# A change to a kernel

A Trainium2 kernel in Tile. Each change is traced through the code before it is run; then its result is given, and at the end why.

## The inputs

From the reference program:

~~~python
D_MODEL = 1024
BATCH = 1
SEQ = 1024
DEPTH = 2
DEC_BATCH = 8
DEC_SEQ = 1
PAST_LEN = 8192
PAGE_SIZE = 128
N_A_LAYERS = DEPTH // 2
N_B_LAYERS = DEPTH - N_A_LAYERS
A_HEADS = 8
A_DK = D_MODEL // A_HEADS
A_DV = D_MODEL // A_HEADS
A_CHUNK = 64
B_HEAD_DIM = 64
B_HEADS = D_MODEL // B_HEAD_DIM
B_KV_HEADS = 4
B_GROUP = B_HEADS // B_KV_HEADS
WINDOW = 128
BLOCK = 128
ATTN_SCALE = 1.0 / math.sqrt(B_HEAD_DIM)
N_BUCKETS = 32
MAX_DISTANCE = 128
D_FF = 4 * D_MODEL
EPS = 1e-6
NEG = -1e30
kernel_name = 'yoco_hgrn2_swa_sink_decoder'
_drawn_inputs = setup_inputs
def setup_inputs(seed: int = 0) -> dict:
    key = jax.random.key(seed)
    ks = jax.random.split(key, 24)
    f32 = jnp.float32
    d = D_MODEL
    w_buf = min(WINDOW, PAST_LEN)
    def nrm(k, shape, scale):
        return jax.random.normal(k, shape, f32) * scale
    a_in_cols = 2 * A_HEADS * A_DK + 2 * A_HEADS * A_DV
    return {
        'x_prompt': nrm(ks[0], (BATCH, SEQ, d), 1.0),
        'x_sample': nrm(ks[1], (DEC_BATCH, DEC_SEQ, d), 1.0),
        'state_hgrn': nrm(ks[2], (N_A_LAYERS, DEC_BATCH, A_HEADS, A_DK, A_DV), 0.3),
        'cache_k_win': nrm(ks[3], (DEC_BATCH, w_buf, B_KV_HEADS, B_HEAD_DIM), 1.0),
        'cache_v_win': nrm(ks[4], (DEC_BATCH, w_buf, B_KV_HEADS, B_HEAD_DIM), 1.0),
        'w_a_in': nrm(ks[5], (N_A_LAYERS, d, a_in_cols), d ** -0.5),
        'a_lb': nrm(ks[6], (N_A_LAYERS + 1, A_HEADS * A_DK), 0.5),
        'a_gnorm': 1.0 + nrm(ks[7], (N_A_LAYERS, A_DV), 0.02),
        'w_a_out': nrm(ks[8], (N_A_LAYERS, A_HEADS * A_DV, d), (A_HEADS * A_DV) ** -0.5),
        'g_mix': 1.0 + nrm(ks[9], (DEPTH, d), 0.02),
        'g_mlp': 1.0 + nrm(ks[10], (DEPTH, d), 0.02),
        'g_kv': 1.0 + nrm(ks[11], (d,), 0.02),
        'w_kv': nrm(ks[12], (d, 2 * B_KV_HEADS * B_HEAD_DIM), d ** -0.5),
        'w_b_q': nrm(ks[13], (N_B_LAYERS, d, B_HEADS * B_HEAD_DIM), d ** -0.5),
        'b_sink': nrm(ks[14], (N_B_LAYERS, B_HEADS), 0.5),
        'w_b_out': nrm(ks[15], (N_B_LAYERS, B_HEADS * B_HEAD_DIM, d), (B_HEADS * B_HEAD_DIM) ** -0.5),
        'rel_bias': nrm(ks[16], (N_BUCKETS, B_HEADS), 0.5),
        'w_up': nrm(ks[17], (DEPTH, d, D_FF), d ** -0.5),
        'w_down': nrm(ks[18], (DEPTH, D_FF, d), D_FF ** -0.5),
        'g_final': 1.0 + nrm(ks[19], (d,), 0.02),
    }
def setup_inputs(seed=0):
    import zlib
    import numpy as np
    out = dict(_drawn_inputs(seed))
    spreads = {}
    factors = {'a_gnorm': 4.24, 'g_kv': 22.423, 'b_sink': 8.0, 'g_final': 23.147, 'g_mlp': 3.61}
    for name, (base, spread) in spreads.items():
        noise = np.random.default_rng([zlib.crc32(name.encode()), seed]).standard_normal(out[name].shape)
        drawn = base * np.exp(spread * noise) if base else spread * noise
        out[name] = jnp.asarray(drawn.astype(out[name].dtype))
    for name, factor in factors.items():
        out[name] = (out[name] * factor).astype(out[name].dtype)
    return out
~~~

## The kernel

This version passes the check below. Parts that the changes do not touch are left out, as marked.

~~~python
from contextlib import ExitStack
import concourse.bass as bass
import concourse.tile as tile
from concourse import mybir
from concourse._compat import with_exitstack
from concourse.masks import make_identity
F32 = mybir.dt.float32
F32R = mybir.dt.float32r
U32 = mybir.dt.uint32
AF = mybir.ActivationFunctionType
ALU = mybir.AluOpType
PSUM = bass.MemoryType.PSUM
DRAM = bass.MemoryType.DRAM
P = 128
D = 1024
SEQ = 1024
NS = 8
T = SEQ + NS
NK = D // P
NCH = 3
CH = T // NCH
H = 8
HB = 16
KV = 4
DFF = 4096
FG = 4
# ... lines 27 to 32 stand in the diff
@with_exitstack
def trunk(ctx: ExitStack, tc: tile.TileContext, x_prompt, x_sample, state_hgrn, cache_k, cache_v,
          w_a_in, a_lb, a_gnorm, w_a_out, g_mix, g_mlp, g_kv, w_kv, w_b_q, b_sink, w_b_out,
          rel_bias, w_up, w_down, g_final, picks,
          y_prompt, y_sample, st_prompt, st_sample, kc_prompt, vc_prompt, kc_sample, vc_sample):
    nc = tc.nc
    V, S, G, PE, SY = nc.vector, nc.scalar, nc.gpsimd, nc.tensor, nc.sync
    cp = ctx.enter_context(tc.tile_pool(name="const", bufs=1))
    ap = ctx.enter_context(tc.tile_pool(name="act", bufs=NA))
    wp = ctx.enter_context(tc.tile_pool(name="wts", bufs=2))
    pp = ctx.enter_context(tc.tile_pool(name="psum", bufs=8, space=PSUM))
    dp = ctx.enter_context(tc.tile_pool(name="dram", bufs=1, space=DRAM))
    n_tile = [0]
    def uid(name):
        n_tile[0] += 1
        return f"{name}_{n_tile[0]}"
    def A(dt=F32, name="a"):
        return ap.tile([P, T], dt, tag="a", name=uid(name))
    def ps():
        return pp.tile([P, 512], F32, tag="ps", name=uid("ps"))
    CS = [slice(c * CH, (c + 1) * CH) for c in range(NCH)]
    FC = [slice(0, 384), slice(384, 768), slice(768, T)]
    HALF = (slice(0, 512), slice(512, 1024))
    def f32(t):
        return t.bitcast(F32)
    def blk(i):
        return slice(i * P, (i + 1) * P)
    setup = A(F32, "setup")
    rows, rel = setup[:57, :P], setup[:33, P:P + HB + 2 * P + 1]
    rbn = setup[:33, 480:480 + P].rearrange("p (i b h) -> p i b h", i=2, h=HB // 2)
    for r0, src in ((0, g_mix), (16, g_mlp), (32, a_lb)):
        S.dma_start(out=rows[r0:r0 + 16], in_=src.rearrange("l (k p) -> (l k) p", p=P))
    S.dma_start(out=rows[48:56], in_=g_kv.rearrange("(k p) -> k p", p=P))
    S.dma_start(out=rows[56:57], in_=a_gnorm)
    S.dma_start(out=rel[:32, :HB], in_=rel_bias)
    S.dma_start(out=rel[32:33, :HB], in_=b_sink)
    S.dma_start(out=rel[:, HB:], in_=picks)
    xin = {}
    def load_x(i):
        xin[i] = t = A(F32, "xin")
        if i < NBLK:
            SY.dma_start(out=t[:, :D], in_=x_prompt[0, blk(i), :])
        else:
            SY.dma_start(out=t[:NS, :D], in_=x_sample[:, 0, :])
# ... lines 77 to 82 left out
    V.memset(ones_d, 1.0 / D)
    eps_t = cp.tile([P, 1], F32, name="eps_t")
    V.memset(eps_t, EPS)
    o = ps()
    PE.transpose(out=o[:, :57], in_=rows, identity=ident[:57, :57])
    cols = cp.tile([P, 57], F32, name="cols")
    V.tensor_copy(out=cols, in_=o[:, :57])
    gm0, gm1, gl0, gl1, a0, a1, gkv = (cols[:, i * NK:(i + 1) * NK] for i in range(7))
# ... lines 91 to 94 left out
    for i in range(2):
        V.tensor_scalar(out=rbn[:, i], in0=rel[:, i * HG:(i + 1) * HG].unsqueeze(1).broadcast_to([33, NS, HG]),
                        scalar1=-1.0, scalar2=None, op0=ALU.mult)
    V.tensor_scalar(out=rel[:, :HB], in0=rel[:, :HB], scalar1=-1.0, scalar2=None, op0=ALU.mult)
    o = ps()
    for i in range(2):
        PE.matmul(o[:64, i * (P + 1):(i + 1) * (P + 1)], lhsT=rbn[:, i].rearrange("p b h -> p (b h)"),
                  rhs=rel[:, HB:HB + P + 1], start=True, stop=True)
    PE.matmul(o[:, 2 * P + 2:2 * P + 2 + HB], lhsT=rel[:, HB + P + 1:], rhs=rel[:, :HB], start=True, stop=True)
    bias_s = cp.tile([64, 2, P + 1], F32, name="bias_s")
    V.tensor_copy(out=bias_s, in_=o[:64, :2 * P + 2].rearrange("p (i c) -> p i c", i=2))
    nsk = cp.tile([P, HB], F32, name="nsk")
    V.tensor_copy(out=nsk, in_=o[:, 2 * P + 2:2 * P + 2 + HB])
    vrow = cp.tile([HB, 384], F32, name="vrow")
    V.memset(vrow, BIG)
    o = ps()
    PE.matmul(o[:HB, :P], lhsT=rel[:, :HB], rhs=rel[:, HB:HB + P], start=True, stop=True)
    V.tensor_copy(out=vrow[:, P:2 * P], in_=o[:HB, :P])
    scr = dp.tile([HB, P * 384], F32, name="scr")
    scr_t = scr[:, :P * 383].rearrange("h (r c) -> r h c", c=383)
    def toeplitz(g):
# ... lines 116 to 143 stand in the diff
        for i in (1, 0, 2):
            w_in_spec(i * D + h * P)
        if 1 <= h < H - 1:
            w_in_spec(3 * D + (h - 1) * P)
    w_in_spec(3 * D + (H - 2) * P)
# ... lines 149 to 159 stand in the diff
    b_order = ["k0", "v0", 0, 1, 2, 3, "k1", "v1", 4, 5, 6, 7]
    for e in b_order:
        if isinstance(e, str):
            specs.append(dict(src=w_kv, k0=0, nk=NK, c0=(0 if e[0] == "k" else 2 * P) + int(e[1]) * P, ncols=P, g=gkv))
        else:
            specs.append(dict(src=w_b_q[0], k0=0, nk=NK, c0=e * P, ncols=P, g=gm1))
    for k0 in (0, NK // 2):
        for m in range(NK // 2):
            specs.append(dict(src=w_b_out[0], k0=k0, nk=NK // 2, c0=m * 2 * P, ncols=2 * P))
    mlp_specs(1)
    taken, R = [0], None
    def want_raw(n):
        while len(raws) < min(n, len(specs)):
            raws.append(load_raw(**specs[len(raws)]))
# ... lines 174 to 190 stand in the diff
        for step in side[j:]:
            step()
    def job(xs, evac, w=None, col=0, cuts=CS, late=None):
        st = {}
        def step(k, i):
# ... lines 196 to 206 stand in the diff
                    evac(st["o"])
                else:
                    late.append(lambda: evac(st["o"]))
        n = len(xs)
        return [lambda k=k, i=i: step(k, i) for k in range(n) for i in range(3)]
    def split(t):
        h = A(F32R, "h")
        S.activation(out=h, in_=t, func=AF.Copy)
        l = A(F32R, "l")
        V.tensor_tensor(out=l, in0=t, in1=f32(h), op=ALU.subtract)
        return h, l
    def newton(dst, s_ps, r0, tmp):
        V.tensor_tensor(out=tmp, in0=r0, in1=r0, op=ALU.mult)
        V.scalar_tensor_tensor(out=tmp, in0=s_ps, scalar=EPS, in1=tmp, op0=ALU.add, op1=ALU.mult)
        V.tensor_scalar(out=tmp, in0=tmp, scalar1=-0.5, scalar2=1.5, op0=ALU.mult, op1=ALU.add)
        V.tensor_tensor(out=dst, in0=r0, in1=tmp, op=ALU.mult)
    def rstd(dst, parts, n, r0, tmp):
        o = ps()[:, :n]
        for i, t in enumerate(parts):
            PE.matmul(o, lhsT=ones_d, rhs=t, start=(i == 0), stop=(i == len(parts) - 1))
        S.activation(out=r0, in_=o, func=AF.Ln, bias=eps_t)
        S.activation(out=r0, in_=r0, func=AF.Exp, scale=-0.5)
        newton(dst, o, r0, tmp)
    class Stats:
        def __init__(self, eng):
            self.sum, self.last, self.eng = None, None, eng
        def add(self, t, last=False):
            sq = A(F32, "sq")
            S.activation(out=sq, in_=t, func=AF.Square)
            if last:
                self.last = sq
            elif self.sum is None:
                self.sum = sq
            else:
                self.eng.tensor_tensor(out=self.sum, in0=self.sum, in1=sq, op=ALU.add)
        def rstd(self):
            r0, R, tmp = A(F32, "r0"), A(F32, "R"), A(F32, "tmp")
            for cs in CS:
                rstd(R[:, cs], [t[:, cs] for t in (self.sum, self.last) if t is not None], CH, r0[:, cs], tmp[:, cs])
            return R
    want_raw(1)
    for i in range(NBLK // 2, NBLK):
        load_x(i)
    want_raw(2)
    xs = [(A(F32R, "h"), A(F32R, "l")) for _ in range(NK)]
    total, sq0 = A(F32, "total"), []
    for n, part in enumerate((2, 0, 1)):
        want_w(max(0, n - 1))
        for k in range(NK):
            o = ps()
            if part < 2:
                cs = HALF[part]
                for j in range(4):
                    PE.transpose(out=o[:, blk(j)], in_=xin[part * 4 + j][:, blk(k)], identity=ident)
            else:
                cs = slice(SEQ, T)
                PE.transpose(out=o[:, :NS], in_=xin[NBLK][:NS, blk(k)], identity=ident[:NS, :NS])
            o = o[:, :cs.stop - cs.start]
            S.activation(out=xs[k][0][:, cs], in_=o, func=AF.Copy)
# ... lines 266 to 275 left out
    V.tensor_tensor(out=am, in0=a0, in1=a1, op=ALU.max)
    V.tensor_tensor(out=a0, in0=a0, in1=am, op=ALU.subtract)
    V.tensor_tensor(out=a1, in0=a1, in1=am, op=ALU.subtract)
    S.activation(out=a0, in_=a0, func=AF.Exp)
    S.activation(out=a1, in_=a1, func=AF.Exp)
    V.tensor_tensor(out=a1, in0=a0, in1=a1, op=ALU.add)
    V.reciprocal(out=a1, in_=a1)
    lb = cp.tile([P, NK], F32, name="lb")
    V.tensor_tensor(out=lb, in0=a0, in1=a1, op=ALU.mult)
    oml = cp.tile([P, NK], F32, name="oml")
    V.tensor_scalar(out=oml, in0=lb, scalar1=-1.0, scalar2=1.0, op0=ALU.mult, op1=ALU.add)
    stats = Stats(V)
    stats.sum = total
    def opening(dense, late):
        nonlocal R
        mix(dense, [])
        R = stats.rstd()
        for f in late:
            f()
    hctx = ExitStack()
    hp = hctx.enter_context(tc.tile_pool(name="hgrn", bufs=2))
# ... lines 297 to 305 left out
    G.affine_select(out=tri_f, in_=tri_f, pattern=[[1, P]], base=0, channel_multiplier=-1,
                    compare_op=ALU.is_ge, fill=0.0)
# ... lines 308 to 319 left out
    def scaled(name, then):
        def evac(o):
# ... lines 322 to 326 left out
    def head_jobs(h, late=None):
# ... lines 328 to 375 left out
    def head_core(hd):
        h = hd.h
        st = {}
        def turned(src, key, half):
            def f():
                if half == 0:
                    st[key] = A(F32, key)
                o = ps()
                for j in range(4):
                    PE.transpose(out=o[:, blk(j)], in_=getattr(hd, src)[:, blk(half * 4 + j)], identity=ident)
                S.activation(out=st[key][:, HALF[half]], in_=o, func=AF.Copy)
# ... lines 387 to 402 left out
        def inner(half):
            def f():
                o = ps()
                a = o.rearrange("p (j t) -> p j t", t=P)
                for j in range(4):
                    jj = half * 4 + j
                    c0, c1, c2 = jj * P, jj * P + 64, (jj + 1) * P
                    PE.matmul(a[0:64, j, 0:64], lhsT=hd.ka[:, c0:c1], rhs=hd.qa[:, c0:c1], start=True, stop=True)
                    PE.matmul(a[64:128, j, 64:128], lhsT=hd.ka[:, c1:c2], rhs=hd.qa[:, c1:c2], start=True, stop=True)
                    PE.matmul(a[0:64, j, 64:128], lhsT=hd.ko[:, jj, :], rhs=hd.qo[:, jj, :], start=True, stop=True)
                m = attm[half]
                V.copy_predicated(m[0:64], tri[0:64].unsqueeze(1).broadcast_to([64, 4, P]), a[0:64])
                V.copy_predicated(m[64:128, :, 64:128], tri[64:128, 64:128].unsqueeze(1).broadcast_to([64, 4, 64]),
                                  a[64:128, :, 64:128])
            return f
        def states(half):
            def f():
                if half == 0:
                    st["s"] = A(F32, "st")
                    st["fin"] = hp.tile([P, P], F32, tag="sfin", name=uid("sfin"))
                s = st["s"]
                o = ps()
                for j in range(4):
                    jj = half * 4 + j
                    PE.matmul(o[:, blk(j)], lhsT=st["ksT"][:, blk(jj)], rhs=st["vT"][:, blk(jj)], start=True, stop=True)
                for j in range(4):
                    jj = half * 4 + j
                    if jj == 0:
                        V.tensor_copy(out=s[:, blk(1)], in_=o[:, blk(j)])
                    else:
                        V.scalar_tensor_tensor(out=st["fin"] if jj == NBLK - 1 else s[:, blk(jj + 1)], in0=s[:, blk(jj)],
                                               scalar=hd.dec[:, jj:jj + 1], in1=o[:, blk(j)], op0=ALU.mult, op1=ALU.add)
                if half:
                    G.dma_start(out=st_prompt[0, 0, h], in_=st["fin"])
# ... lines 437 to 449 left out
            def f():
                if half == 0:
                    hd.o = A(F32, "o")
                o = ps()
                for j in range(4):
                    jj = half * 4 + j
                    PE.matmul(o[:, blk(j)], lhsT=attm[half][:, j, :], rhs=st["vT"][:, blk(jj)], start=True, stop=(jj == 0))
                    if jj:
                        PE.matmul(o[:, blk(j)], lhsT=hd.qi[:, blk(jj)], rhs=st["s"][:, blk(jj)], start=False, stop=True)
                normed(hd.o[:, HALF[half]], o, P, 4)
# ... lines 460 to 471 left out
    def gate_job(hd):
# ... lines 473 to 476 left out
        return job(xs, scaled("g", got_g))
    def gate_steps(hd):
        def f(half):
            o = ps()
            if half < 2:
                cs = HALF[half]
                for j in range(4):
                    PE.transpose(out=o[:, blk(j)], in_=hd.o[:, blk(half * 4 + j)], identity=ident)
            else:
                cs = slice(SEQ, T)
                PE.transpose(out=o[:, :NS], in_=hd.so, identity=ident[:NS, :NS])
            V.tensor_tensor(out=hd.g[:, cs], in0=o[:, :cs.stop - cs.start], in1=hd.g[:, cs], op=ALU.mult)
        return [lambda i=i: f(i) for i in range(3)]
    heads = []
    for h in range(H):
        late = [] if h == 0 else None
        hd, dense = head_jobs(h, late)
        if h == 0:
            opening(dense[:6 * NK], late)
            dense = dense[6 * NK:]
        side = (gate_steps(heads[h - 2]) if h > 1 else []) + (head_core(heads[h - 1]) if h else [])
        mix(dense, side)
        heads.append(hd)
        if 1 <= h < H - 1:
            mix(gate_job(heads[h - 1]), [])
    og = []
    def split_g(h):
        og.append(split(heads[h].g))
    mix(gate_job(heads[H - 2]) + gate_job(heads[H - 1]),
        head_core(heads[H - 1]) + [lambda h=h: split_g(h) for h in range(4)] + gate_steps(heads[H - 2]))
    for f in gate_steps(heads[H - 1]):
        f()
    for h in range(4, H):
        split_g(h)
    hctx.close()
    def out_proj(ins):
        nonlocal xs, stats
        new, st = [], Stats(G)
        def evac(m):
            def f(o):
                t = A(F32, "y")
                G.tensor_tensor(out=t, in0=f32(xs[m][0]), in1=f32(xs[m][1]), op=ALU.add)
                for c, cs in enumerate(CS):
                    V.tensor_tensor(out=t[:, cs], in0=o[c], in1=t[:, cs], op=ALU.add)
                new.append(split(t))
                st.add(t, last=(m == NK - 1))
            return f
        for m in range(NK):
            mix(job(ins, evac(m)), [])
        xs, stats = new, st
# ... lines 527 to 539 stand in the diff
                r, h, l = A(F32, "r"), A(F32R, "h"), A(F32R, "l")
                for c, cs in enumerate(FC):
                    V.scalar_tensor_tensor(out=r[:, cs], in0=o[c], scalar=0.0, in1=R[:, cs], op0=ALU.max, op1=ALU.mult)
                    S.activation(out=r[:, cs], in_=r[:, cs], func=AF.Square)
                    S.activation(out=h[:, cs], in_=r[:, cs], func=AF.Copy)
# ... lines 545 to 581 stand in the diff
    bctx = ExitStack()
    bp = bctx.enter_context(tc.tile_pool(name="swa", bufs=2))
    def one(shape, name, dt=F32):
        return bp.tile(shape, dt, tag=name, bufs=1, name=name)
    newrows = dp.tile([2, NS, 2 * P], F32, name="newrows")
    qz = [one([P, NS * 64], f"qz{i}") for i in range(2)]
    for t in qz:
        V.memset(t, 0.0)
    def diag(t, h):
        return t[:, h:h + 72 * (NS - 1) + 1:72]
    keys, vals, queries, aTs = {}, {}, {}, {}
    def row_tile():
        return bp.tile([P, P], F32, tag="rows", bufs=3, name=uid("rows"))
    def cache_rows(t, jt, i, dst):
        o = ps()
        PE.transpose(out=o[:, :P], in_=t[:, SEQ - P:SEQ], identity=ident)
        PE.transpose(out=o[:NS, P:2 * P], in_=t[:, SEQ:], identity=ident)
        c, n = row_tile(), row_tile()
        V.tensor_copy(out=c, in_=o[:, :P])
        V.tensor_copy(out=n[:NS], in_=o[:NS, P:2 * P])
        G.dma_start(out=dst[0].rearrange("t h d -> t (h d)")[:, blk(jt)], in_=c)
        G.dma_start(out=newrows[i, :, blk(jt)], in_=n[:NS])
    def k_job(jt, late=None):
        def got_k(kt):
            for e in range(2):
                kh, kl = A(F32R, "KH"), A(F32R, "KL")
                own = slice(e * 64, e * 64 + 64)
                for z in range(2):
                    S.activation(out=kh[z * 64:(z + 1) * 64, :SEQ], in_=kt[own, :SEQ], func=AF.Copy)
                for z in range(2):
                    V.tensor_tensor(out=kl[z * 64:(z + 1) * 64, :SEQ], in0=kt[own, :SEQ], in1=f32(kh[own, :SEQ]),
                                    op=ALU.subtract)
                keys[2 * jt + e] = kh, kl
            cache_rows(kt, jt, 0, kc_prompt)
        return job(xs, scaled("kT", got_k), late=late)
    def v_job(jt, late=None):
        def got_v(vt):
            vh, vl = A(F32R, "VH"), A(F32R, "VL")
            for half in range(2):
                o = ps()
                for j in range(4):
                    PE.transpose(out=o[:, blk(j)], in_=vt[:, blk(half * 4 + j)], identity=ident)
                S.activation(out=vh[:, HALF[half]], in_=o, func=AF.Copy)
                V.tensor_tensor(out=vl[:, HALF[half]], in0=o, in1=f32(vh[:, HALF[half]]), op=ALU.subtract)
            vals[jt] = vh, vl
            cache_rows(vt, jt, 1, vc_prompt)
        return job(xs, scaled("vT", got_v), late=late)
    def q_job(m):
        def evac(o):
            q = A(F32, "q")
            for c, cs in enumerate(CS):
                V.scalar_tensor_tensor(out=q[:, cs], in0=o[c], scalar=-0.125, in1=R[:, cs], op0=ALU.mult, op1=ALU.mult)
            qs = []
            hh = ((m // 2) % 2) * 64
            for e in range(2):
                t = A(F32R, f"qs{e}")
                own, other = slice(e * 64, e * 64 + 64), slice((1 - e) * 64, (1 - e) * 64 + 64)
                S.activation(out=t[own, :SEQ], in_=q[own, :SEQ], func=AF.Copy)
# ... lines 640 to 647 left out
    def scores(B):
        m, i = divmod(B, NBLK)
        qs, bias = queries[m]
        k0 = 0 if i else P
# ... lines 652 to 689 left out
        S.activation(out=ph[:, t0:], in_=ov[:, t0:], func=AF.Copy)
        V.tensor_tensor(out=pl[:, t0:], in0=ov[:, t0:], in1=f32(ph[:, t0:]), op=ALU.subtract)
        phs[B] = ph, pl
    def weighted(B):
# ... lines 694 to 701 left out
        steps = []
        for t in range(0 if i else 1, 2):
            kb = i - 1 + t
            wh, wl = (v[:, kb * P + hh:kb * P + hh + 64] for v in vals[m // 4])
# ... lines 706 to 716 left out
    def window(which, i):
        cache, n, _ = caches[which]
# ... lines 719 to 721 left out
        G.dma_start(out=tb(t)[0:P - 1], in_=cache[bs, 1:P].rearrange("b t h d -> t b (h d)"))
        G.dma_start(out=tb(t)[P - 1:P], in_=newrows[n:n + 1, bs, :])
    def window_out(which, i):
        G.dma_start(out=caches[which][2][4 * i:4 * i + 4].rearrange("b t h d -> t b (h d)"), in_=tb(win[which, i]))
    def sample_steps(jt):
        st = {}
# ... lines 728 to 730 left out
            def f():
                if half == 0:
                    st["kT"] = A(F32, "kwT")
                o = ps()
                for n in range(4):
                    PE.transpose(out=o[:, blk(n)], in_=rows("k", 4 * half + n), identity=ident)
                V.tensor_copy(out=st["kT"][:, HALF[half]], in_=o)
            return f
        def sc():
# ... lines 740 to 745 left out
            nb, nk = bias_s[:, jt, :P], bias_s[:, jt, P:P + 1]
# ... lines 747 to 774 left out
    def ticks(m, extra=()):
        extra, out = list(extra), []
        for B in range(m * NBLK, (m + 1) * NBLK):
# ... lines 778 to 783 left out
            for _ in range(-(-len(extra) // left)):
                out.append(extra.pop(0))
# ... lines 786 to 789 left out
    late = []
    opening(k_job(0, late), late)
    mix(v_job(0) + q_job(0), [])
    for m, es in enumerate(([1], [2], [3, "k1"], ["v1", 4], [5], [6], [7])):
# ... lines 794 to 799 left out
        if m == 5:
            s0, s1 = sample_steps(0), sample_steps(1)
            extra = s0[:2] + s1[:2] + s0[2:] + [lambda i=i: window_out("k", i) for i in range(2)]
        if m == 6:
            extra = [lambda i=i: window_out("v", i) for i in range(2)]
        mix(dense, ticks(m, extra))
    heads_a = [split(aTs[m]) for m in range(4)]
    ys, new = [], []
    st = Stats(G)
    def add_evac(m, last):
        def f(o):
            for c, cs in enumerate(CS):
                V.tensor_tensor(out=ys[m][:, cs], in0=o[c], in1=ys[m][:, cs], op=ALU.add)
            if last:
                new.append(split(ys[m]))
                st.add(ys[m], last=(m == NK - 1))
        return f
    def half_pass(ins, last):
        dense = []
        for m in range(NK):
            def w(m=m, cell=half_w):
                if not last:
                    y = A(F32, "y")
                    G.tensor_tensor(out=y, in0=f32(xs[m][0]), in1=f32(xs[m][1]), op=ALU.add)
                    ys.append(y)
                if m % 2 == 0:
                    cell["w"] = take_w()
                return cell["w"]
            dense += job(ins, add_evac(m, last), w=w, col=(m % 2) * P)
        return dense
    half_w = {}
    first = half_pass(heads_a, False)
    side = ticks(NK - 1, s1[2:])
    for B in range(NK * NBLK, NK * NBLK + LP):
        if B - LT < NK * NBLK:
            side.append(lambda B=B: turn(B - LT))
        side.append(lambda B=B: weighted(B - LP))
    mix(first[:72], side)
    mix(first[72:], [])
    mix(half_pass([split(aTs[m]) for m in range(4, NK)], True), [])
    bctx.close()
    xs, stats = new, st
# ... lines 842 to 853 stand in the diff
            n = cs.stop - cs.start
            blocks = range(cs.start // P, -(-cs.stop // P))
            widths = [P if i < NBLK else NS for i in blocks]
            rc = cp.tile([P, 3, 3], F32, tag="rc", bufs=2, name=uid("rc"))
            def norm():
                o = ps()
                for j, w in enumerate(widths):
                    PE.matmul(o[:w, j:j + 1], lhsT=sq[:, j * P:j * P + w], rhs=ones_d[:, 0:1], start=True, stop=True)
                for p, js in ((P, [j for j, w in enumerate(widths) if w == P]), (NS, [j for j, w in enumerate(widths) if w == NS])):
                    if js:
                        c = slice(js[0], js[-1] + 1)
                        S.activation(out=rc[:p, 0, c], in_=o[:p, c], func=AF.Ln, bias=eps_t[:p])
                        S.activation(out=rc[:p, 0, c], in_=rc[:p, 0, c], func=AF.Exp, scale=-0.5)
                        newton(rc[:p, 2, c], o[:p, c], rc[:p, 0, c], rc[:p, 1, c])
            def out_block(j, i, w, t, half):
                def f():
                    o = ps()
                    for q in range(4):
                        PE.transpose(out=o[:w, blk(q)], in_=ys[half * 4 + q][:, i * P:i * P + w], identity=ident)
                    V.scalar_tensor_tensor(out=t[:w, HALF[half]], in0=o[:w], scalar=rc[:w, 2, j:j + 1],
                                           in1=gfb[:w, HALF[half]], op0=ALU.mult, op1=ALU.mult)
                    if half and i < NBLK:
                        SY.dma_start(out=y_prompt[0, blk(i), :], in_=t[:, :D])
                    elif half:
                        SY.dma_start(out=y_sample[:, 0, :], in_=t[:NS, :D])
                return f
            steps = [norm]
            for j, (i, w) in enumerate(zip(blocks, widths)):
                t = A(F32, "yo")
                steps += [out_block(j, i, w, t, half) for half in range(2)]
            return steps
        side = []
        for cs in FC:
            n = cs.stop - cs.start
            sq = A(F32, "sqc")[:, :n]
            dense = []
            def evac(m, cs=cs, n=n, sq=sq):
                def f(o):
                    y = ys[m][:, cs]
                    V.tensor_tensor(out=y, in0=o[0], in1=y, op=ALU.add)
                    if m == 0:
                        S.activation(out=sq, in_=y, func=AF.Square)
                    else:
                        t = A(F32, "sq")[:, :n]
                        S.activation(out=t, in_=y, func=AF.Square)
                        (V if m == NK - 1 else G).tensor_tensor(out=sq, in0=sq, in1=t, op=ALU.add)
                return f
            for m in range(NK):
                dense += job(us, evac(m), w=lambda m=m: ws[m // 2], col=(m % 2) * P, cuts=[cs])
            mix(dense, side)
            side = [lambda: None] * 3 + close(cs, sq)
        for f in side:
            f()
    mlp(1, final=finish)
_INS = ['x_prompt', 'x_sample', 'state_hgrn', 'cache_k_win', 'cache_v_win', 'w_a_in', 'a_lb', 'a_gnorm', 'w_a_out',
        'g_mix', 'g_mlp', 'g_kv', 'w_kv', 'w_b_q', 'b_sink', 'w_b_out', 'rel_bias', 'w_up', 'w_down', 'g_final']
# ... lines 910 to 920 left out
def kernel(**inputs):
# ... lines 922 to 928 left out
    for name in _INS:
        a = _np.ascontiguousarray(inputs[name])
        arrays[f"in_{name}_dram"] = a
        args.append(nc.dram_tensor(f"in_{name}_dram", a.shape, _mybir.dt.from_np(a.dtype), kind="ExternalInput").ap())
    a = _picks()
    arrays["picks_dram"] = a
    args.append(nc.dram_tensor("picks_dram", a.shape, _mybir.dt.from_np(a.dtype), kind="ExternalInput").ap())
    for i, shape in enumerate(_OUTS):
        args.append(nc.dram_tensor(f"out_{i}_dram", shape, F32, kind="ExternalOutput").ap())
# ... lines 938 to 941 left out
~~~

## The check

Each version is built for the chip and then run in the instruction-level simulator with its race detector on. The run must end, and the outputs must be finite and agree with the reference within bounds. A version can fail by a data race, a semaphore race, a deadlock, NaN or inf, wrong values, a read of memory that it has not written, or a refusal by the build. The simulator fills memory that was never written with NaN and refuses most reads of bytes that still belong to an earlier tile. Tile gives a tile its slot at its first write; tiles of one tag take their slots in the order in which the code first writes them, while other ready work may be reordered; a deadlock over slots is found when the kernel is built.

## Change 1, to the kernel above

~~~diff
--- before.py
+++ after.py
@@ -27,6 +27,9 @@
 NBLK = SEQ // P
 NG = DFF // (FG * P)
 NA = 36
+NR, NW = 2, 5
+TH = T // 2
+CQ = T // 4
 LT, LP = 2, 3
 EPS = 1e-6
 BIG = 1e30
@@ -116,28 +119,67 @@
         hs = slice(2 * g, 2 * g + 2)
         tc.keep_in_program_order(G.dma_start(out=scr[hs].rearrange("h (r c) -> h r c", c=384),
                                              in_=vrow[hs].unsqueeze(1).broadcast_to([2, P, 384])))
-    def load_raw(src, k0, nk, c0, ncols, **_):
-        raw = wp.tile([P, nk, ncols], F32, tag="wraw", bufs=3, name=uid("wr"))
-        SY.dma_start(out=raw, in_=src[k0 * P:(k0 + nk) * P, c0:c0 + ncols].rearrange("(k p) c -> p k c", p=P))
+    def load_raw(src, k0, nk, c0, ncols, c1=None, **_):
+        raw = wp.tile([P, NK * P], F32, tag="wraw", bufs=NR, name=uid("wr")).rearrange("p (k c) -> p k c", k=nk)
+        rows_of = src[k0 * P:(k0 + nk) * P].rearrange("(k p) c -> p k c", p=P)
+        if c1 is None:
+            SY.dma_start(out=raw, in_=rows_of[:, :, c0:c0 + ncols])
+        else:
+            SY.dma_start(out=raw[:, :, :P], in_=rows_of[:, :, c0:c0 + P])
+            SY.dma_start(out=raw[:, :, P:], in_=rows_of[:, :, c1:c1 + P])
         return raw
+    def unit(nk):
+        t = wp.tile([P, 2, NK * P // 2], F32R, tag="w", bufs=NW, name=uid("w"))
+        return t[:, 0].rearrange("p (k c) -> p k c", k=nk), t[:, 1].rearrange("p (k c) -> p k c", k=nk)
     def split_w(raw, k0, nk, ncols, g=None, uniform=None, **_):
-        hi = wp.tile([P, nk, ncols], F32R, tag="whi", name=uid("wh"))
-        lo = wp.tile([P, nk, ncols], F32R, tag="wlo", name=uid("wl"))
-        if g is not None:
-            for k in range(nk):
-                S.activation(out=hi[:, k], in_=raw[:, k], func=AF.Copy, scale=g[:, k0 + k:k0 + k + 1])
-                V.scalar_tensor_tensor(out=lo[:, k], in0=raw[:, k], scalar=g[:, k0 + k:k0 + k + 1],
-                                       in1=f32(hi[:, k]), op0=ALU.mult, op1=ALU.subtract)
-        elif uniform is not None:
-            S.activation(out=hi, in_=raw, func=AF.Copy, scale=uniform)
-            V.scalar_tensor_tensor(out=lo.rearrange("p k c -> p (k c)"), in0=raw.rearrange("p k c -> p (k c)"),
-                                   scalar=uniform, in1=f32(hi).rearrange("p k c -> p (k c)"),
-                                   op0=ALU.mult, op1=ALU.subtract)
-        else:
-            S.activation(out=hi, in_=raw, func=AF.Copy)
-            V.tensor_tensor(out=lo, in0=raw, in1=f32(hi), op=ALU.subtract)
-        return hi, lo
-    specs, raws, loaded = [], [], []
+        out = []
+        for i in range(2):
+            n = nk // 2
+            hi, lo = unit(n)
+            part = raw[:, i * n:(i + 1) * n]
+            if g is not None:
+                for j in range(n):
+                    k = k0 + i * n + j
+                    S.activation(out=hi[:, j], in_=part[:, j], func=AF.Copy, scale=g[:, k:k + 1])
+                    V.scalar_tensor_tensor(out=lo[:, j], in0=part[:, j], scalar=g[:, k:k + 1],
+                                           in1=f32(hi[:, j]), op0=ALU.mult, op1=ALU.subtract)
+            elif uniform is not None:
+                S.activation(out=hi, in_=part, func=AF.Copy, scale=uniform)
+                V.scalar_tensor_tensor(out=lo.rearrange("p k c -> p (k c)"), in0=part.rearrange("p k c -> p (k c)"),
+                                       scalar=uniform, in1=f32(hi).rearrange("p k c -> p (k c)"),
+                                       op0=ALU.mult, op1=ALU.subtract)
+            else:
+                S.activation(out=hi, in_=part, func=AF.Copy)
+                V.tensor_tensor(out=lo, in0=part, in1=f32(hi), op=ALU.subtract)
+            out += [(hi[:, j], lo[:, j]) for j in range(n)]
+        return out
+    def split_quad(raw):
+        q = {}
+        a11, a12, a21, a22 = raw[:, :2, :P], raw[:, 2:, :P], raw[:, :2, P:], raw[:, 2:, P:]
+        s1 = mlp_pool[0].tile([P, 2, P], F32, tag="s1", bufs=1, name=uid("s1"))
+        def parts(src, names):
+            if len(names) == 2:
+                hi, lo = unit(4)
+            else:
+                t = mlp_pool[0].tile([P, 2, 2, P], F32R, tag="s1w", bufs=1, name=uid("s1w"))
+                hi, lo = t[:, 0], t[:, 1]
+            S.activation(out=hi, in_=src, func=AF.Copy)
+            V.tensor_tensor(out=lo, in0=src, in1=f32(hi), op=ALU.subtract)
+            for i, n in enumerate(names):
+                q[n] = [(hi[:, 2 * i + j], lo[:, 2 * i + j]) for j in range(2)]
+        def tt(out, in0, in1, op):
+            ENG_S.tensor_tensor(out=out, in0=in0, in1=in1, op=op)
+        return q, [lambda: tt(s1, a21, a22, ALU.add),
+                   lambda: parts(raw[:, :, :P], ("a11", "a12")),
+                   lambda: tt(a21, a11, a21, ALU.subtract),
+                   lambda: tt(a11, s1, a11, ALU.subtract),
+                   lambda: tt(a12, a12, a11, ALU.subtract),
+                   lambda: parts(raw[:, :, :P], ("s2", "s4")),
+                   lambda: parts(raw[:, :, P:], ("s3", "a22")),
+                   lambda: None,
+                   lambda: parts(s1, ("s1",))]
+    specs, raws, loaded, mlp_pool, pend = [], [], [], [None], []
+    ENG_S, ENG_T = G, G
     def w_in_spec(c):
         specs.append(dict(src=w_a_in[0], k0=0, nk=NK, c0=c, ncols=P, g=gm0))
     for h in range(H):
@@ -149,11 +191,17 @@
     w_in_spec(3 * D + (H - 1) * P)
     def mlp_specs(layer):
         for g in range(NG):
-            for f in range(FG):
+            for i, f in enumerate(mlp_order(g)):
                 specs.append(dict(src=w_up[layer], k0=0, nk=NK, c0=(g * FG + f) * P, ncols=P, g=gl[layer]))
-            if layer == 0 or g < NG - 1:
-                for m in range(NK // 2):
-                    specs.append(dict(src=w_down[layer], k0=g * FG, nk=FG, c0=m * 2 * P, ncols=2 * P))
+                if i == 0 and g:
+                    for m in range(NK // 2):
+                        specs.append(dict(src=w_down[layer], k0=(g - 1) * FG, nk=FG, c0=m * P,
+                                          c1=m * P + D // 2, ncols=2 * P))
+        if layer == 0:
+            for m in range(NK // 2):
+                specs.append(dict(src=w_down[layer], k0=(NG - 1) * FG, nk=FG, c0=m * 2 * P, ncols=2 * P))
+    def mlp_order(g):
+        return (0, 2, 1, 3) if g < NG - 1 else (0, 1, 2, 3)
     for m in range(NK):
         specs.append(dict(src=w_a_out[0], k0=0, nk=NK, c0=m * P, ncols=P, uniform=gn))
     mlp_specs(0)
@@ -174,17 +222,27 @@
     def want_w(n):
         want_raw(n)
         while len(loaded) < min(n, len(specs)):
-            loaded.append(split_w(raws[len(loaded)], **specs[len(loaded)]))
+            n = len(loaded)
+            if "c1" in specs[n]:
+                q, steps = split_quad(raws[n])
+                loaded.append(q)
+                pend.extend(steps)
+            else:
+                loaded.append(split_w(raws[n], **specs[n]))
     def take_w():
         n = taken[0]
         taken[0] += 1
+        while pend:
+            pend.pop(0)()
         want_w(n + 2)
-        want_raw(n + 3)
+        want_raw(n + NR)
         return loaded[n]
     def mix(dense, side):
         j = 0
         for i, step in enumerate(dense):
             step()
+            if pend:
+                pend.pop(0)()
             while j < len(side) and (j + 1) * len(dense) <= (i + 1) * len(side):
                 side[j]()
                 j += 1
@@ -196,11 +254,11 @@
             if k == 0 and i == 0:
                 st["w"] = w() if w else take_w()
                 st["o"] = [ps()[:, :c.stop - c.start] for c in cuts]
-            hi, lo = st["w"]
+            hi, lo = st["w"][k]
             xh, xl = xs[k]
             ww, xx = ((hi, xh), (lo, xh), (hi, xl))[i]
             for c, cs in enumerate(cuts):
-                PE.matmul(st["o"][c], lhsT=ww[:, k, col:col + P], rhs=xx[:, cs],
+                PE.matmul(st["o"][c], lhsT=ww[:, col:col + P], rhs=xx[:, cs],
                           start=(k == 0 and i == 0), stop=(k == n - 1 and i == 2))
             if k == n - 1 and i == 2:
                 if late is None:
@@ -527,13 +585,18 @@
     def mlp(layer, final=None):
         nonlocal xs, stats
         ys, new, st = [], [], Stats(G)
-        def up_evac(us):
+        mctx = ExitStack()
+        mp = mlp_pool[0] = mctx.enter_context(tc.tile_pool(name="mlp", bufs=6))
+        def up_evac(us, keep=None):
             def f(o):
                 r = A(F32, "r")
                 for c, cs in enumerate(CS):
                     V.scalar_tensor_tensor(out=r[:, cs], in0=o[c], scalar=0.0, in1=R[:, cs], op0=ALU.max, op1=ALU.mult)
                 S.activation(out=r, in_=r, func=AF.Square)
-                us.append(split(r))
+                if keep is None:
+                    us.append(split(r))
+                else:
+                    keep.append(r)
             return f
         def up_evac_cut(us):
             def f(o):
@@ -545,37 +608,126 @@
                     V.tensor_tensor(out=l[:, cs], in0=r[:, cs], in1=f32(h[:, cs]), op=ALU.subtract)
                 us.append((h, l))
             return f
-        def down_evac(g, m):
+        h1, h2 = slice(0, TH), slice(TH, T)
+        def M(name):
+            return mp.tile([P, T], F32R, tag="u", name=uid(name))
+        def two(src, hi, lo):
+            S.activation(out=hi, in_=src, func=AF.Copy)
+            V.tensor_tensor(out=lo, in0=src, in1=f32(hi), op=ALU.subtract)
+        def up_evac_quad(rs, pairs, side):
             def f(o):
-                if g == 0:
-                    y = A(F32, "y")
-                    G.tensor_tensor(out=y, in0=f32(xs[m][0]), in1=f32(xs[m][1]), op=ALU.add)
-                    ys.append(y)
+                r = A(F32, "r")
+                for c, cs in enumerate(CS):
+                    V.scalar_tensor_tensor(out=r[:, cs], in0=o[c], scalar=0.0, in1=R[:, cs], op0=ALU.max, op1=ALU.mult)
+                S.activation(out=r, in_=r, func=AF.Square)
+                rs.append(r)
+                if len(rs) % 2:
+                    return
+                r1, b11 = rs[-2], M("b11")
+                two(r1[:, h1], b11[:, h1], b11[:, h2])
+                b = dict(b11=(b11[:, h1], b11[:, h2]))
+                pairs.append(b)
+                def tt(out, in0, in1):
+                    ENG_T.tensor_tensor(out=out, in0=in0, in1=in1, op=ALU.subtract)
+                def both(r, at1, at2, tile_of):
+                    h, l = tile_of("h"), tile_of("l")
+                    two(r, h, l)
+                    for n, at in ((at1, h1), (at2, h2)):
+                        if n:
+                            b[n] = (h[:, at], l[:, at])
+                tt(r1[:, h1], r1[:, h2], r1[:, h1])
+                tt(r1[:, h2], r[:, h2], r1[:, h2])
+                both(r, "b21", "b22", lambda n: A(F32R, n))
+                side.append(lambda: tt(r[:, h2], r[:, h2], r1[:, h1]))
+                side.append(lambda: both(r1, "t1", "t3", lambda n: A(F32R, n)))
+                side.append(lambda: tt(r[:, h1], r[:, h1], r[:, h2]))
+                side.append(lambda: both(r, "t4", "t2", M))
+            return f
+        QUAD = ("a11 b11", "a12 b21", "s2 t2", "s1 t1", "s4 b22", "s3 t3", "a22 t4")
+        def down_quad(m, pairs):
+            st = {}
+            def step(p, c):
+                if not st:
+                    st["w"] = take_w()
+                    st["du"], st["u3"] = A(F32, "du"), A(F32, "u3")
+                a, b = p.split()
+                o = ps()[:, :CQ]
+                for k in range(2):
+                    hi, lo = st["w"][a][k]
+                    xh, xl = (t[:, c * CQ:(c + 1) * CQ] for t in pairs[k][b])
+                    for n, (ww, xx) in enumerate(((hi, xh), (lo, xh), (hi, xl))):
+                        PE.matmul(o, lhsT=ww, rhs=xx, start=(k == 0 and n == 0), stop=(k == 1 and n == 2))
+                p1, u2, u3 = (t[:, i:i + CQ] for t, i in ((st["du"], c * CQ), (st["du"], TH + c * CQ), (st["u3"], c * CQ)))
+                y11, y12, y21, y22 = (ys[m + i * NK // 2][:, j * TH + c * CQ:j * TH + (c + 1) * CQ]
+                                      for i in range(2) for j in range(2))
+                def add(out, in0, in1, eng=V):
+                    eng.tensor_tensor(out=out, in0=in0, in1=in1, op=ALU.add)
+                if a == "a11":
+                    S.activation(out=p1, in_=o, func=AF.Copy)
+                elif a == "a12":
+                    add(y11, o, y11)
+                    add(y11, y11, p1, G)
+                elif a == "s2":
+                    add(u2, o, p1)
+                elif a == "s1":
+                    add(y22, o, y22)
+                    add(y12, o, y12)
+                elif a == "s4":
+                    add(y12, o, y12)
+                    add(y12, y12, u2, G)
+                elif a == "s3":
+                    add(u3, o, u2)
+                    add(y22, y22, u3, G)
+                else:
+                    add(y21, o, y21)
+                    add(y21, y21, u3, G)
+            return [lambda p=p, c=c: step(p, c) for p in QUAD for c in range(2)]
+        def down_evac(m):
+            def f(o):
                 y = ys[m]
                 for c, cs in enumerate(CS):
                     V.tensor_tensor(out=y[:, cs], in0=o[c], in1=y[:, cs], op=ALU.add)
-                if g == NG - 1:
-                    new.append(split(y))
-                    st.add(y, last=(m == NK - 1))
+                new.append(split(y))
+                st.add(y, last=(m == NK - 1))
             return f
+        def residual(m):
+            y = A(F32, "y")
+            G.tensor_tensor(out=y, in0=f32(xs[m][0]), in1=f32(xs[m][1]), op=ALU.add)
+            ys.append(y)
+        prev, side = None, []
         for g in range(NG):
-            us = []
-            if g == 0:
-                late = []
-                opening(job(xs, up_evac(us), late=late), late)
-            for f in range(1 if g == 0 else 0, FG):
-                if final and g == NG - 1 and f == FG - 1:
-                    mix(job(xs, up_evac_cut(us), cuts=FC), [])
+            us, rs, pairs = [], [], []
+            for i, f in enumerate(mlp_order(g)):
+                nxt = []
+                evac = up_evac_quad(rs, pairs, nxt) if g < NG - 1 else up_evac(us, rs if i == 0 else None)
+                if g == 0 and i == 0:
+                    late = []
+                    opening(job(xs, evac, late=late), late)
+                elif final and g == NG - 1 and i == FG - 1:
+                    mix(job(xs, up_evac_cut(us), cuts=FC), side)
                 else:
-                    mix(job(xs, up_evac(us)), [])
+                    if g == 0:
+                        side = side + [lambda m=m: residual(m) for m in ((0, 1, 2), (3, 4, 5), (6, 7))[i - 1]]
+                    mix(job(xs, evac), side)
+                side = nxt
+                if i == 0 and g:
+                    for m in range(NK // 2):
+                        mix(down_quad(m, prev), side)
+                        side = []
+                    if g == NG - 1:
+                        us.append(split(rs[0]))
+            prev = pairs
             if layer == 0:
                 toeplitz(g)
-            if final and g == NG - 1:
-                return final(us, ys)
-            for m in range(NK):
-                if m % 2 == 0:
-                    w = take_w()
-                mix(job(us, down_evac(g, m), w=lambda: w, col=(m % 2) * P), [])
+        if final:
+            final(us, ys)
+            mctx.close()
+            return
+        for m in range(NK):
+            if m % 2 == 0:
+                w = take_w()
+            mix(job(us, down_evac(m), w=lambda: w, col=(m % 2) * P), [])
+        mctx.close()
         xs, stats = new, st
     out_proj(og)
     mlp(0)
@@ -842,12 +994,12 @@
     def finish(us, ys):
         ws = []
         for s in range(NK // 2):
-            raw = wp.tile([P, FG, 2 * P], F32, tag="wraw", bufs=3, name=uid("wr"))
+            raw = wp.tile([P, NK * P], F32, tag="wraw", bufs=NR, name=uid("wr")).rearrange("p (k c) -> p k c", k=FG)
             SY.dma_start(out=raw, in_=w_down[1][DFF - FG * P:, s * 2 * P:(s + 1) * 2 * P].rearrange("(k p) c -> p k c", p=P))
             hi, lo = (A(F32R, n)[:, :FG * 2 * P].rearrange("p (k c) -> p k c", k=FG) for n in ("wh", "wl"))
             S.activation(out=hi, in_=raw, func=AF.Copy)
             V.tensor_tensor(out=lo, in0=raw, in1=f32(hi), op=ALU.subtract)
-            ws.append((hi, lo))
+            ws.append([(hi[:, k], lo[:, k]) for k in range(FG)])
         gfb = A(F32, "gfb")
         S.dma_start(out=gfb[:, :D], in_=g_final.rearrange("(o d) -> o d", o=1).broadcast_to([P, D]))
         def close(cs, sq):
~~~

### Trace

1. Hunks in order.
- Constants: `NR, NW = 2, 5`, `TH` = 516, `CQ` = 258.
- `load_raw`: tag `wraw` goes from 3 slots to 2, with an optional second column range `c1`.
- `unit` and `split_w`: tag `w` with 5 slots of 4096 B replaces `whi`/`wlo`; the result becomes a list of (hi, lo) per k.
- `split_quad`: new deferred steps and tags `s1`, `s1w`.
- `mlp_specs`: new order, with down weights placed one group later.
- `take_w`/`mix`: `pend` is drained.
- `job`: indexes `st["w"][k]`.
- `mlp`: new pool with tag `u` (6 slots), and a seven-product down projection through `down_quad`.
- `finish`: raw shape, and `ws` as lists.

2. Shapes. The raw tile is [128, 1024]. With nk=8 it views as 8x128, with nk=4 as 4x256. `unit(n)` has halves of 512 elements: 4x128 for n=4, 2x256 for n=2. `w_b_out` uses nk=4 and `col` 0 or 128 into 256 columns, which fits. `g[:, k:k+1]` with k = k0 + i*n + j covers 0..7. The quad load fills columns 0..127 from c0 and 128..255 from c0+512, so both halves are written before `split_quad` reads them.

3. Is the weight algebra right? The order is s1 = a21+a22; save a11, a12; a21 becomes a11-a21 = s3; a11 becomes s1-a11 = s2; a12 becomes a12-s2 = s4. Then `parts(raw[:, :, :P], ("s2", "s4"))` and `("s3", "a22")` take the right regions: k 0,1 first, k 2,3 second. a22 is untouched. In `parts`, `hi[:, 2*i+j]` matches.

4. Activations. Order (0,2,1,3) pairs f0 with f2 and f1 with f3, so pair k holds rows k and k+2, as a11[k] and a12[k] need. r1.h1 becomes b12-b11 = t1, after b11 was saved by `two`. r1.h2 becomes b22-b12 = t3. b21 and b22 are split before r changes. Then r.h2 = b22-t1 = t2 and r.h1 = b21-t2, which is minus the usual t4. `both(r, "t4", "t2", M)` names h1 and h2 in that order.

5. Combination. y11 gets P(a12 b21)+p1. u2 = P(s2 t2)+p1. y22 and y12 both get P(s1 t1). y12 gets P(s4 b22)+u2. u3 = u2+P(s3 t3) goes to y22 and y21. y21 adds the product with the negated t4, which matches C21 = u3 - a22*t4. This is the Winograd identity, term by term. Columns: c=1, j=1 ends at 516+516 = 1032 = T; `du` ends at 1032, `u3` at 516. Each product fits one bank, 258*4 = 1032 B, and its six matmuls open with a single start. Every `add` has one PSUM operand at most, and every `G` add is SBUF only.

6. Could a matmul be issued before its deferred weights? Steps of unit n+1 enter `pend` at take n, and `while pend: pend.pop(0)()` at take n+1 drains them before `loaded[n+1]` is returned. The 14 dense steps pop all 9 anyway, and the 24 steps of an up job do too.

7. `wraw` with 2 slots. Take n brings raws up to index n+1, which reuses the slot of n-1. Unit n-1's last in-place step was drained at take n-1, and unit n's at take n, before any new raw load. For take n+1, raw n+2 replaces raw n, whose readers are emitted. Each load waits only for earlier work.

8. `w` with 5 slots.
- Regular to regular: 2+2.
- Regular to quad: 2+3 = 5.
- Quad to quad: 3 live, n+1's first unit after dense step 1, its second after step 5 (5 live), its third after step 6. The third needs one slot back: the `("a11","a12")` unit was last read in dense steps 2 and 3, earlier in the PE stream, so the wait resolves.
- Quad to regular: `split_w` writes 2 at once beside 3, total 5, with q2's units read only by earlier matmuls.

`s1w` has one slot: step 8 writes it after dense steps 6 and 7, the last s1 matmuls. `s1` is rewritten only after the previous `parts(s1)`. No cycle.

9. Tag `a` with 36 slots, at a middle group. xs 16, ys 8, R 1 = 25. Each pair keeps b21/b22 (2) and t1/t3 (2): 8 for two pairs, 33. During the next group's i=0 job, side step 2 needs t1/t3 while r1 and r live: 25+8+2 = 35. r1 then goes, and the evac's new r makes 35 again, because side[3], which reads the old r, is emitted after the evac. Afterwards the old r goes: 34, and `du`, `u3` bring 36. Does the second quad need a 37th? It reuses the first's `du`, `u3`, whose last readers precede it. At g=7 the sum is the same, since `split(rs[0])` comes after the quads. This fits exactly.

10. Tag `u`: b11, t4h, t4l per pair, 6 for two pairs. The next `M("b11")` comes at i=1, after the four quads. Covered.

11. Group 0: residuals 3, 3, 2 fill ys in order 0..7 before the first quad at g=1. Consumption order is f0, four quads, the remaining f's, then four regular downs for layer 0, as in `mlp_specs`. In g=7 `mlp_order` is 0,1,2,3 and us is appended f0 first. `keep is None` distinguishes an empty list correctly. Layer 1 sends us to `finish`, where `ws[m // 2]` yields (hi, lo) for 4 k.

12. Space. `a`: 36*4128 = 148608. `wts`: 8192+20480 = 28672; the old sum was 12288+16384 = 28672, so other phases are unchanged. `mlp`: 6*4128+1024+2048 = 27840. Sum 205120. Printed constants with 32 B padding: ones_d 512, eps 32, cols 256, bias_s 1056, nsk 64, vrow 1536, lb and oml 64, rc 128, ident about 512: 4160. Total 209280 against about 212,800, leaving about 3,500 B. Some constants are in unprinted lines, so this margin is not proved; `gn` and `am` would be small. The `hgrn` and `swa` pools are closed while `mlp` is open.

13. PSUM has 8 banks: an up job holds 3, quads one each, evacuated promptly. The side steps use none. Rounding: hi/lo splits with three products are kept, and one Winograd level adds modest cancellation in fp32.

14. Weighing. No fault was found. The riskiest places are the 36th `a` slot at `u3`, closed by `side[3]` being emitted before the first quad, and the sixth `w` unit, closed by the QUAD order that retires a11/a12 first. The remaining risk is the space margin of about 3.5 KB and the numerical bound. The forecast is a pass.

Verdict before the run: it passes the check (chance of passing: 83 in 100).

### Result

The version passed the check.

## Why change 1 passed

A near version deadlocked:

~~~text
DeadlockException: Deadlock detected!
Tile u3_1538_12682 (needed by I-12792, InstTensorTensor from kernel.py::661) is waiting for a slot of tag 'a' of pool 'act' (bufs=36); all of that tag's slots are held by R_694_6094, du_1537_12681, h_1496_12339, h_1504_12403, h_1517_12558, h_1528_12623, h_1531_12669, h_614_5313, h_624_5407, h_634_5502, h_644_5597, h_654_5692, h_664_5787, h_674_5882, h_684_5989, l_1497_12340, l_1505_12404, l_1518_12559, l_1529_12624, l_1532_12671, l_615_5315, l_625_5409, l_635_5504, l_645_5599, l_655_5694, l_665_5789, l_675_5884, l_685_5991, y_706_6175, y_707_6201, y_712_6241, y_723_6330, y_724_6341, y_726_6357 [cut]
[cut]
~~~

From that version to this one:

~~~diff
--- before.py
+++ after.py
@@ -588,5 +588,5 @@
         mctx = ExitStack()
         mp = mlp_pool[0] = mctx.enter_context(tc.tile_pool(name="mlp", bufs=6))
-        def up_evac(us):
+        def up_evac(us, keep=None):
             def f(o):
                 r = A(F32, "r")
@@ -594,5 +594,8 @@
                     V.scalar_tensor_tensor(out=r[:, cs], in0=o[c], scalar=0.0, in1=R[:, cs], op0=ALU.max, op1=ALU.mult)
                 S.activation(out=r, in_=r, func=AF.Square)
-                us.append(split(r))
+                if keep is None:
+                    us.append(split(r))
+                else:
+                    keep.append(r)
             return f
         def up_evac_cut(us):
@@ -697,5 +700,5 @@
             for i, f in enumerate(mlp_order(g)):
                 nxt = []
-                evac = up_evac_quad(rs, pairs, nxt) if g < NG - 1 else up_evac(us)
+                evac = up_evac_quad(rs, pairs, nxt) if g < NG - 1 else up_evac(us, rs if i == 0 else None)
                 if g == 0 and i == 0:
                     late = []
@@ -712,4 +715,6 @@
                         mix(down_quad(m, prev), side)
                         side = []
+                    if g == NG - 1:
+                        us.append(split(rs[0]))
             prev = pairs
             if layer == 0:
~~~

The tightest place is tag `a` (36 slots) during the four quads of the last group. Live there are 16 `xs` tiles, 8 `ys` and `R`: 25. Each of the two previous pairs keeps h and l of b21/b22 and of t1/t3 in tag `a`: 8 more, 33. The first up job of the group has just ended, and its result must survive the quads, because they are mixed in straight after i = 0. `evac = ... up_evac(us, rs if i == 0 else None)` with `keep.append(r)` holds it as one tile, 34. `du` and `u3` make 36. `us.append(split(rs[0]))` comes only after the four quads, whose reads release the pair tiles.

The near version called `split(r)` at once, so an h and an l were live instead of one r: 35, then `du` 36, and `u3` was the 37th. Its message agrees: 13 h, 13 l, `R`, `du` and the y tiles (six printed before the cut, eight by the code) are 36 holders, with `u3` waiting. The h and l of that early `split(r)` are read only by the final down pass, whose other inputs need tiles of tag `a` first written after `u3`, so the wait cannot end. That a slot is taken at first write comes from the stated check. That it is held until the last access is not stated there, but the list of holders in the message agrees with it.

On a chip. No chip run of this version is shown, and a pass in the simulator leaves that open.

The trace in hindsight. The forecast was right, and step 9 decided it: it counts 33 before the up result, 34 with the kept r, 36 with `du` and `u3`, and names the late `split(rs[0])` as the reason g = 7 does not exceed this. Step 14 names only `side[3]` as closing the place; that line frees the old r, while the kept single r is the other half. Step 12 rested on left-out constants and a guess that `gn` and `am` are small; the pass settles that the space suffices. It also settles, for the inputs run, the numerical doubt of step 13 and the order of the `w` units in step 8.

To carry over. When work is inserted between a producer and its late consumer, recount the pool tag at the inserted work's own allocations, in the last group as well as a middle one, and count whether the waiting result is held as one tile or as a split pair.
